# Down-projection phase: gate-weight, residual and gain loads moved to the sync queue in pinned program order, with a new gate-weight schedule

A Trainium2 kernel in Tile, reviewed for correctness before it was run.

## The reference

~~~python
import numpy as np
import jax, jax.numpy as jnp
from jax import lax
D_MODEL = 1024
BATCH = 1
SEQ = 1024
DEPTH = 1
PLE_DIM = 256
NSA_HEADS = 8
NSA_GROUPS = 2
NSA_HPG = NSA_HEADS // NSA_GROUPS
HEAD_DIM = 64
CMP_LEN = 32
CMP_STRIDE = 16
CMP_HIDDEN = 256
SEL_LEN = 64
SEL_TOP = 16
WINDOW = 512
Q_BLOCK = 128
FORCE_SCORE = 1e4
CONV_CH = 512
CONV_WIDTH = 31
D_FF = 2816
FFN_CONV_WIDTH = 3
EPS = 1e-6
NEG = -1e30
NSA_Q = NSA_HEADS * HEAD_DIM
NSA_KV = 3 * 2 * NSA_GROUPS * HEAD_DIM
NSA_GATE = 3 * NSA_HEADS
CONV_IN = 2 * CONV_CH
MERGE = 2 * D_MODEL
N_IN = NSA_Q + NSA_KV + NSA_GATE + CONV_IN + MERGE
IN_SPLITS = (NSA_Q, NSA_Q + NSA_KV, NSA_Q + NSA_KV + NSA_GATE, NSA_Q + NSA_KV + NSA_GATE + CONV_IN)
kernel_name = "hybrid_nsa_conformer_convffn_ple"
def rmsnorm(x, g):
    xf = x.astype(jnp.float32)
    y = xf * lax.rsqrt(jnp.mean(xf * xf, axis=-1, keepdims=True) + EPS)
    return (y * g.astype(jnp.float32)).astype(x.dtype)
def layernorm(x, g, b):
    xf = x.astype(jnp.float32)
    mu = jnp.mean(xf, axis=-1, keepdims=True)
    xc = xf - mu
    y = xc * lax.rsqrt(jnp.mean(xc * xc, axis=-1, keepdims=True) + EPS)
    return (y * g.astype(jnp.float32) + b.astype(jnp.float32)).astype(x.dtype)
def causal_dwconv(x, w, b):
    k = w.shape[0]
    c = x.shape[-1]
    y = lax.conv_general_dilated(x, w[:, None, :].astype(x.dtype), window_strides=(1,),
                                 padding=((k - 1, 0),), dimension_numbers=('NWC', 'WIO', 'NWC'),
                                 feature_group_count=c)
    return y + b
def masked_softmax(logits, mask):
    logits = jnp.where(mask, logits.astype(jnp.float32), NEG)
    return jnp.where(mask, jax.nn.softmax(logits, axis=-1), 0.0)
def compress(kv, pos, w1, w2):
    s = kv.shape[2]
    n_cmp = (s - CMP_LEN) // CMP_STRIDE + 1
    idx = np.arange(n_cmp)[:, None] * CMP_STRIDE + np.arange(CMP_LEN)[None, :]
    blocks = kv[:, :, idx] + pos
    flat = blocks.reshape(blocks.shape[0], blocks.shape[1], n_cmp, CMP_LEN * HEAD_DIM)
    return jax.nn.gelu(flat @ w1) @ w2
def cmp_to_sel_matrix(n_cmp, n_sel):
    c0 = np.arange(n_cmp) * CMP_STRIDE
    j0 = np.arange(n_sel) * SEL_LEN
    lo = np.maximum(c0[:, None], j0[None, :])
    hi = np.minimum(c0[:, None] + CMP_LEN, j0[None, :] + SEL_LEN)
    return (np.maximum(hi - lo, 0) / CMP_LEN).astype(np.float32)
def nsa_attention(q, kc, vc, ks, vs, kw, vw):
    b, g, hg, s, dh = q.shape
    scale = dh ** -0.5
    n_cmp = kc.shape[2]
    n_sel = s // SEL_LEN
    top = min(SEL_TOP, n_sel)
    cmp_end = jnp.arange(n_cmp) * CMP_STRIDE + CMP_LEN - 1
    sel_map = jnp.asarray(cmp_to_sel_matrix(n_cmp, n_sel))
    ks_blk = ks.reshape(b, g, n_sel, SEL_LEN, dh)
    vs_blk = vs.reshape(b, g, n_sel, SEL_LEN, dh)
    kw_pad = jnp.pad(kw, ((0, 0), (0, 0), (WINDOW, 0), (0, 0)))
    vw_pad = jnp.pad(vw, ((0, 0), (0, 0), (WINDOW, 0), (0, 0)))
    bi = jnp.arange(b)[:, None, None, None]
    gi = jnp.arange(g)[None, :, None, None]
    jsel = jnp.arange(n_sel)
    def query_block(qb_idx):
        t0 = qb_idx * Q_BLOCK
        qb = lax.dynamic_slice_in_dim(q, t0, Q_BLOCK, axis=3) * scale
        t = t0 + jnp.arange(Q_BLOCK)
        lc = jnp.einsum('bghqd,bgcd->bghqc', qb, kc)
        pc = masked_softmax(lc, cmp_end[None, :] <= t[:, None])
        o_c = jnp.einsum('bghqc,bgcd->bghqd', pc.astype(vc.dtype), vc)
        imp = jnp.einsum('bghqc,cj->bgqj', pc, sel_map)
        cur = (t // SEL_LEN)[:, None]
        forced = (jsel[None, :] == 0) | (jsel[None, :] == cur) | (jsel[None, :] == cur - 1)
        valid = jsel[None, :] <= cur
        imp = jnp.where(valid, jnp.where(forced, FORCE_SCORE, imp), NEG)
        _, sel_idx = lax.top_k(imp, top)
        kg = ks_blk[bi, gi, sel_idx]
        vg = vs_blk[bi, gi, sel_idx]
        ls = jnp.einsum('bghqd,bgqnkd->bghqnk', qb, kg).reshape(b, g, hg, Q_BLOCK, top * SEL_LEN)
        kpos = sel_idx[..., None] * SEL_LEN + jnp.arange(SEL_LEN)
        ms = (kpos <= t[None, None, :, None, None]).reshape(b, g, 1, Q_BLOCK, top * SEL_LEN)
        ps = masked_softmax(ls, ms).reshape(b, g, hg, Q_BLOCK, top, SEL_LEN)
        o_s = jnp.einsum('bghqnk,bgqnkd->bghqd', ps.astype(vg.dtype), vg)
        kwb = lax.dynamic_slice_in_dim(kw_pad, t0, WINDOW + Q_BLOCK, axis=2)
        vwb = lax.dynamic_slice_in_dim(vw_pad, t0, WINDOW + Q_BLOCK, axis=2)
        spos = t0 - WINDOW + jnp.arange(WINDOW + Q_BLOCK)
        dist = t[:, None] - spos[None, :]
        mw = (dist >= 0) & (dist < WINDOW) & (spos[None, :] >= 0)
        lw = jnp.einsum('bghqd,bgkd->bghqk', qb, kwb)
        pw = masked_softmax(lw, mw)
        o_w = jnp.einsum('bghqk,bgkd->bghqd', pw.astype(vwb.dtype), vwb)
        return (o_c, o_s, o_w)
    o_c, o_s, o_w = lax.map(query_block, jnp.arange(s // Q_BLOCK))
    def unblock(o):
        return jnp.transpose(o, (1, 2, 3, 0, 4, 5)).reshape(b, g, hg, s, dh)
    return (unblock(o_c), unblock(o_s), unblock(o_w))
def setup_inputs(seed: int = 0) -> dict:
    key = jax.random.key(seed)
    ks = jax.random.split(key, 32)
    f32 = jnp.float32
    def nrm(k, shape, fan_in):
        return jax.random.normal(k, shape, f32) * (fan_in ** -0.5)
    def gain(k, shape):
        return 1.0 + 0.05 * jax.random.normal(k, shape, f32)
    def small(k, shape):
        return 0.02 * jax.random.normal(k, shape, f32)
    L = DEPTH
    return {
        "x": jax.random.normal(ks[0], (BATCH, SEQ, D_MODEL), f32),
        "p": jax.random.normal(ks[1], (DEPTH, BATCH, SEQ, PLE_DIM), f32),
        "g_mix": gain(ks[2], (L, D_MODEL)),
        "w_in": nrm(ks[3], (L, D_MODEL, N_IN), D_MODEL),
        "cmp_pos_k": small(ks[4], (L, CMP_LEN, HEAD_DIM)),
        "cmp_pos_v": small(ks[5], (L, CMP_LEN, HEAD_DIM)),
        "w_cmp_k1": nrm(ks[6], (L, CMP_LEN * HEAD_DIM, CMP_HIDDEN), CMP_LEN * HEAD_DIM),
        "w_cmp_k2": nrm(ks[7], (L, CMP_HIDDEN, HEAD_DIM), CMP_HIDDEN),
        "w_cmp_v1": nrm(ks[8], (L, CMP_LEN * HEAD_DIM, CMP_HIDDEN), CMP_LEN * HEAD_DIM),
        "w_cmp_v2": nrm(ks[9], (L, CMP_HIDDEN, HEAD_DIM), CMP_HIDDEN),
        "w_o_nsa": nrm(ks[10], (L, NSA_Q, D_MODEL), NSA_Q),
        "conv_w": nrm(ks[11], (L, CONV_WIDTH, CONV_CH), CONV_WIDTH),
        "conv_b": small(ks[12], (L, CONV_CH)),
        "conv_ln_g": gain(ks[13], (L, CONV_CH)),
        "conv_ln_b": small(ks[14], (L, CONV_CH)),
        "w_conv_out": nrm(ks[15], (L, CONV_CH, D_MODEL), CONV_CH),
        "b_conv_out": small(ks[16], (L, D_MODEL)),
        "w_out": nrm(ks[17], (L, D_MODEL, D_MODEL), D_MODEL),
        "g_ffn": gain(ks[18], (L, D_MODEL)),
        "w_up": nrm(ks[19], (L, D_MODEL, 2 * D_FF), D_MODEL),
        "ffn_conv_w": nrm(ks[20], (L, FFN_CONV_WIDTH, 2 * D_FF), FFN_CONV_WIDTH),
        "ffn_conv_b": small(ks[21], (L, 2 * D_FF)),
        "w_down": nrm(ks[22], (L, D_FF, D_MODEL), D_FF),
        "g_ple": gain(ks[23], (L, D_MODEL)),
        "w_ple_gate": nrm(ks[24], (L, D_MODEL, D_MODEL), D_MODEL),
        "w_ple": nrm(ks[25], (L, PLE_DIM, D_MODEL), PLE_DIM),
        "g_final": gain(ks[26], (D_MODEL,)),
    }
def reference(x, p, g_mix, w_in, cmp_pos_k, cmp_pos_v, w_cmp_k1, w_cmp_k2, w_cmp_v1, w_cmp_v2,
              w_o_nsa, conv_w, conv_b, conv_ln_g, conv_ln_b, w_conv_out, b_conv_out, w_out,
              g_ffn, w_up, ffn_conv_w, ffn_conv_b, w_down, g_ple, w_ple_gate, w_ple, g_final):
    b, s, _ = x.shape
    h = x
    for i in range(DEPTH):
        u = rmsnorm(h, g_mix[i])
        z = u @ w_in[i]
        zq, zkv, zg, zc, zm = jnp.split(z, IN_SPLITS, axis=-1)
        q = jnp.transpose(zq.reshape(b, s, NSA_GROUPS, NSA_HPG, HEAD_DIM), (0, 2, 3, 1, 4))
        kv = jnp.transpose(zkv.reshape(b, s, 6, NSA_GROUPS, HEAD_DIM), (2, 0, 3, 1, 4))
        kc = compress(kv[0], cmp_pos_k[i], w_cmp_k1[i], w_cmp_k2[i])
        vc = compress(kv[1], cmp_pos_v[i], w_cmp_v1[i], w_cmp_v2[i])
        o_c, o_s, o_w = nsa_attention(q, kc, vc, kv[2], kv[3], kv[4], kv[5])
        gates = jnp.transpose(jax.nn.sigmoid(zg.reshape(b, s, 3, NSA_GROUPS, NSA_HPG)),
                              (2, 0, 3, 4, 1))[..., None]
        o = gates[0] * o_c + gates[1] * o_s + gates[2] * o_w
        o = jnp.transpose(o, (0, 3, 1, 2, 4)).reshape(b, s, NSA_Q)
        y_a = o @ w_o_nsa[i]
        c_val, c_gate = jnp.split(zc, 2, axis=-1)
        c = c_val * jax.nn.sigmoid(c_gate)
        c = causal_dwconv(c, conv_w[i], conv_b[i])
        c = jax.nn.silu(layernorm(c, conv_ln_g[i], conv_ln_b[i]))
        y_b = c @ w_conv_out[i] + b_conv_out[i]
        ga, gb = jnp.split(jax.nn.sigmoid(zm), 2, axis=-1)
        h = h + (ga * y_a + gb * y_b) @ w_out[i]
        v = rmsnorm(h, g_ffn[i]) @ w_up[i]
        v = causal_dwconv(v, ffn_conv_w[i], ffn_conv_b[i])
        v_gate, v_val = jnp.split(v, 2, axis=-1)
        h = h + (jax.nn.gelu(v_gate) * v_val) @ w_down[i]
        gate = jax.nn.sigmoid(rmsnorm(h, g_ple[i]) @ w_ple_gate[i])
        h = h + gate * (p[i] @ w_ple[i])
    return rmsnorm(h, g_final)
_drawn_inputs = setup_inputs
def setup_inputs(seed=0):
    import zlib
    import numpy as np
    out = dict(_drawn_inputs(seed))
    spreads = {}
    factors = {'g_mix': 2.765,
     'cmp_pos_k': 23.535,
     'cmp_pos_v': 23.793,
     'conv_b': 4.653,
     'conv_ln_g': 2.965,
     'conv_ln_b': 8.0,
     'b_conv_out': 5.347,
     'ffn_conv_b': 3.941,
     'g_ple': 28.101}
    for name, (base, spread) in spreads.items():
        noise = np.random.default_rng([zlib.crc32(name.encode()), seed]).standard_normal(out[name].shape)
        drawn = base * np.exp(spread * noise) if base else spread * noise
        out[name] = __import__('jax').numpy.asarray(drawn.astype(out[name].dtype))
    for name, factor in factors.items():
        out[name] = (out[name] * factor).astype(out[name].dtype)
    return out
~~~

## The kernel before

This version passed the check below.

Parts that the change does not touch are left out, as marked.

~~~python
from contextlib import ExitStack
import numpy as np
import concourse.bass as bass
import concourse.tile as tile
from concourse import mybir
from concourse._compat import with_exitstack
from concourse.masks import make_identity
F32 = mybir.dt.float32
F32R = mybir.dt.float32r
AF = mybir.ActivationFunctionType
ALU = mybir.AluOpType
AX = mybir.AxisListType
T = 1024
D = 1024
NF = 22
NEG = -1e30
EPS = 1e-6
C_CW = 0
C_CB = C_CW + 4 * 31
C_BO = C_CB + 4
C_FW = C_BO + 8
C_FB = C_FW + 44 * 3
C_PK = C_FB + 44
C_PV = C_PK + 16
C_GM = C_PV + 16
C_N = C_GM + 8
@with_exitstack
def tile_hybrid_block(ctx: ExitStack, tc: tile.TileContext, a: dict, out: bass.AP):
    nc = tc.nc
    PS = bass.MemoryType.PSUM
    const = ctx.enter_context(tc.tile_pool(name="const", bufs=1))
    small = ctx.enter_context(tc.tile_pool(name="small", bufs=4))
    wp = ctx.enter_context(tc.tile_pool(name="wp", bufs=2))
    dp = ctx.enter_context(tc.tile_pool(name="dp", bufs=1, space=bass.MemoryType.DRAM))
    cnt = [0]
    def nm(s):
        cnt[0] += 1
        return f"{s}{cnt[0]}"
    class Pool:
        def __init__(self, name, bufs, **kw):
            self.stack = ExitStack()
            self.pool = self.stack.enter_context(tc.tile_pool(name=name, bufs=bufs, reuse_waits="tile", **kw))
        def __call__(self, shape, tag, dt=F32, **kw):
            return self.pool.tile(shape, dt, tag=tag, name=nm(tag), **kw)
        def close(self):
            self.stack.close()
    def weave(*lists):
        items = []
        for li, (l, lo, hi) in enumerate(lists):
            for j, f in enumerate(l):
                items.append((lo + (hi - lo) * (j + 0.5) / len(l), li, f))
        for _, _, f in sorted(items, key=lambda x: x[:2]):
            f()
    cv = const.tile([128, C_N], F32, name="cv")
    ident = const.tile([128, 128], F32, name="ident")
    make_identity(nc, ident)
    nhalf = const.tile([128, 32], F32, name="nhalf")[:, 0:1]
    nc.gpsimd.memset(nhalf, -0.5)
    order, pools = [], {"wp": wp}
    raws, made, raw_of, pair_of = [], [], {}, {}
    ahead = [2]
    lo_eng = [nc.vector]
    def w_fetch():
        while order and len(raws) < ahead[0]:
            key, src, n, pl, th, tl = order.pop(0)
            raw = wp.tile([128, n], F32, tag="wr", bufs=3, name=nm("wr"))
            nc.sync.dma_start(raw if len(src.shape) == 2 else raw.rearrange("p (c n) -> p c n", c=src.shape[1]), src)
            raws.append((key, raw, n, pl, th, tl))
    def w_split(after=None, before=None):
        w_fetch()
        if raws and raws[0][3] in pools:
            key, raw, n, pl, th, tl = raws.pop(0)
            hi = pools[pl].tile([128, n], F32R, tag=th, name=nm("wh"))
            lo = pools[pl].tile([128, n], F32R, tag=tl, name=nm("wl"))
            if before is not None:
                nc.gpsimd.tensor_copy(hi[:, 0:1], before)
            nc.scalar.activation(hi, raw, AF.Copy)
            if after is not None:
                nc.gpsimd.tensor_copy(lo.rearrange("p (c n) -> p c n", n=512)[:, :, 0], after.to_broadcast([128, n // 512]))
            for c0 in range(0, n, 512):
                cs = slice(c0, min(c0 + 512, n))
                lo_eng[0].tensor_tensor(lo[:, cs], raw[:, cs], hi[:, cs], op=ALU.subtract)
            raw_of[key] = raw
            made.append((key, (hi, lo)))
    def w_get(key):
        while not made:
            assert order or raws, key
            w_split()
        k, w = made.pop(0)
        assert k == key, (k, key)
        return w
    def add_w(key, src, n, pl="wp", th="wh", tl="wl"):
# ... lines 93 to 99 left out
    NDENSE, NFILL = 8, 6
# ... lines 101 to 104 left out
    for c in [4] + gate_chunks[:2] + [5] + gate_chunks[2:NDENSE] + [6, 7]:
        add_z(c)
    for j, (k0, nk) in enumerate(((0, 3), (3, 3), (6, 2))):
        add_w(("v", j), a["w_v"][:, 280 * k0:280 * (k0 + nk)], 280 * nk, "qo", "q", "q")
    for c in [0, 1] + gate_chunks[NDENSE:NDENSE + NFILL] + [2, 3] + gate_chunks[NDENSE + NFILL:]:
        add_z(c)
    EARLY, NE = (3,), 4
# ... lines 112 to 123 left out
    LATE = [j for j in range(4) if j not in EARLY]
# ... lines 125 to 134 left out
    def mm3(outs, wh, wl, movs, first, last):
        for j, (mh, ml) in enumerate(movs):
            mm(outs[j], wh, mh, first, False)
            mm(outs[j], wh, ml, False, False)
        for j, (mh, ml) in enumerate(movs):
            mm(outs[j], wl, mh, False, last)
    def rms_a(xt, gb, un):
        ss = small.tile([128, 1], F32, tag="ss", name=nm("ss"))
        nc.scalar.activation(un, xt, AF.Square, accum_out=ss)
        ms = small.tile([128, 1], F32, tag="ms", name=nm("ms"))
        nc.vector.tensor_scalar(ms, ss, 1.0 / D, EPS, op0=ALU.mult, op1=ALU.add)
        rs = small.tile([128, 1], F32, tag="rs", name=nm("rs"))
# ... lines 147 to 162 left out
    def bcast_row(pl, tag, idx, **kw):
        g = pl([128, D], tag, **kw)
        nc.scalar.dma_start(g, a["gains"][idx:idx + 1, :].partition_broadcast(128))
        return g
    def half_tiles(pl, tag, n):
        return [(pl([128, 2, 512], tag, F32R), pl([128, 2, 512], tag, F32R)) for _ in range(n)]
    gt_d = dp.tile([16, 128, T], F32, name="gt_d")
    bp_d = dp.tile([8, 128, T], F32, name="bp_d")
    pw_d = dp.tile([8, 128, D], F32, name="pw_d")
    kv_d = dp.tile([6, 128, T], F32, name="kv_d")
    y_d = dp.tile([8, 128, 512], F32, name="y_d")
    h_d = dp.tile([8, 128, D], F32, name="h_d")
    a_d = dp.tile([8, NF // 2, 128, 512], F32, name="a_d")
    o_d = dp.tile([4, 128, T], F32, name="o_d")
# ... lines 177 to 188 left out
    def a_load(i):
        xs[i] = s2([128, D])
        nc.sync.dma_start(xs[i], a["x"][i * 128:(i + 1) * 128, :])
    def a_norm(i):
        ss = small.tile([128, 1], F32, tag="ss", name=nm("ss"))
        nc.scalar.activation(sq, xs[i], AF.Square, accum_out=ss)
        ms = small.tile([128, 1], F32, tag="ms", name=nm("ms"))
        nc.vector.tensor_scalar(ms, ss, 1.0 / D, EPS, op0=ALU.mult, op1=ALU.add)
        rs = small.tile([128, 1], F32, tag="rs", name=nm("rs"))
# ... lines 198 to 205 left out
    def a_out(th, pt, k):
        hi, lo = u[th][k // 2]
        g = cv[:, C_GM + k:C_GM + k + 1]
        nc.scalar.activation(hi[:, k % 2], pt, AF.Copy, scale=g)
        nc.vector.scalar_tensor_tensor(lo[:, k % 2], pt, g, hi[:, k % 2], op0=ALU.mult, op1=ALU.subtract)
    def zsteps(z, w, th, nk=8, src=None, split=1):
        wh, wl = w
# ... lines 213 to 239 left out
    HS = [slice(0, 512), slice(512, 1024)]
    acc = []
    TAPS = 0.9
# ... lines 243 to 260 left out
    for i in range(4):
        a_load(i)
    nc.sync.dma_start(cv, a["cvec"])
    w_fetch()
    for i in range(4, 8):
# ... lines 266 to 342 left out
    def cmp_w(which):
        cmp["w", which] = [s2([128, 4, 256]) for _ in range(4)]
        for q4 in range(4):
            nc.sync.dma_start(cmp["w", which][q4], a["w_cmp1"][which, q4])
    def cmp_h(which):
        e = cmp[which]
        w2 = cmp["w2", which] = s2([128, 2, 128])
        nc.sync.dma_start(w2, a["w_cmp2"][which])
        hp = tt_()
        for q4 in range(4):
# ... lines 353 to 358 left out
        hb = small.tile([128, 2], F32, tag="hb", name=nm("hb"))
# ... lines 360 to 369 left out
    def cmp_o(which):
        x1, w2 = cmp[which], cmp["w2", which]
        op = tt_()
        if which == 0:
            for hh in range(2):
                mm(op[:, 0:126], w2[:, hh], x1[:, hh], hh == 0, hh == 1)
            for g in range(2):
                src = op[:, 63 * g:63 * g + 63]
                nc.scalar.activation(kcs[:, g, 0, 0:63], src, AF.Copy, scale=0.5)
                nc.vector.scalar_tensor_tensor(kcs[:, g, 1, 0:63], src, 0.5, kcs[:, g, 0, 0:63],
                                               op0=ALU.mult, op1=ALU.subtract)
        else:
            for g in range(2):
# ... lines 383 to 385 left out
            for g in range(2):
                src = op[0:63, 64 * g:64 * g + 64]
                for par in range(2):
                    vd = vcz[64 * par:64 * par + 63, par, g]
                    nc.scalar.activation(vd[:, 0:64], src, AF.Copy, scale=0.5)
                    nc.vector.scalar_tensor_tensor(vd[:, 64:128], src, 0.5, vd[:, 0:64],
                                                   op0=ALU.mult, op1=ALU.subtract)
    def cmp_z(which):
        z, st = zchunk(4 + which)
# ... lines 395 to 402 left out
    side = {1: [lambda: cmp_h(0)], 3: [lambda: cmp_h(1), lambda: cmp_o(0)], 5: [lambda: cmp_o(1)]}
    for j, c in enumerate(gate_chunks[:NDENSE]):
        if j == 2:
            cmp_z(1)
# ... lines 407 to 410 left out
    for r in range(2):
        nc.scalar.dma_start(lnp[:, r], a["ln"][r:r + 1, :].partition_broadcast(128))
    def ln_a(i):
        drain(len(bg))
# ... lines 415 to 417 left out
        st = small.tile([128, 6], F32, tag="st", name=nm("st"))
        nc.vector.bn_stats(st, pt)
        mv = small.tile([128, 2], F32, tag="mv", name=nm("mv"))
        nc.vector.bn_aggr(mv, st)
        ms = small.tile([128, 1], F32, tag="ms", name=nm("ms"))
        nc.vector.tensor_scalar(ms, mv[:, 1:2], EPS, None, op0=ALU.add)
        rs = small.tile([128, 1], F32, tag="rs", name=nm("rs"))
        nc.gpsimd.tensor_tensor(rs, ms, nhalf, op=ALU.pow)
        y = s2([128, 2, 512])
        y0, y1 = y[:, 0], y[:, 1]
        nc.vector.tensor_scalar(y0, pt, mv[:, 0:1], rs, op0=ALU.subtract, op1=ALU.mult)
        nc.gpsimd.tensor_tensor(y0, y0, lnp[:, 0], op=ALU.mult)
        nc.gpsimd.tensor_tensor(y0, y0, lnp[:, 1], op=ALU.add)
# ... lines 431 to 433 left out
    KS, KW, V = {}, {}, {}
# ... lines 435 to 440 left out
    for br in range(2):
# ... lines 442 to 445 left out
        for th in range(2):
            for g in range(2):
                src = z[th][64 * g:64 * g + 64]
                off = 64 if br == 0 and g == 0 else 0
                KK = KS[g] if br == 0 else KW[g]
# ... lines 451 to 455 left out
        for p in range(2):
            nc.sync.dma_start(kv_d[2 * br + p], (KS, KW)[br][1][p].bitcast(F32))
    wv = []
    for j, nk in enumerate((3, 3, 2)):
        hi, lo = w_get(("v", j))
        for k in range(nk):
# ... lines 462 to 485 left out
    for p in range(2):
        nc.sync.dma_start(kv_d[4 + p], V[1][p].rearrange("p a b d -> p (a b d)").bitcast(F32))
    Q = [[None] * 4 for _ in range(2)]
    def q_end(c, z):
# ... lines 490 to 520 left out
    O = [[None] * 4 for _ in range(2)]
    obank, cbank = {}, {}
    LAG = 3
# ... lines 524 to 550 left out
    def qk_steps(un):
        i, g = un.i, un.g
        KK = KS[g] if un.br == 1 else KW[g]
        th, t0 = i // 4, 128 * (i % 4)
        def step(h, si):
# ... lines 556 to 563 left out
            S = un.S[:, h]
# ... lines 565 to 592 left out
    NAHEAD = 2
# ... lines 594 to 596 left out
    def soft_steps(un):
# ... lines 598 to 611 left out
        def c_sub():
            C, cmx = cbank[i]
            nc.gpsimd.tensor_tensor(C, C, cmx.unsqueeze(2).to_broadcast([128, 4, 64]), op=ALU.subtract)
            nc.scalar.activation(C, C, AF.Exp)
        def c_norm():
# ... lines 617 to 628 left out
    def av_steps(un):
# ... lines 630 to 633 left out
        def bstep(b):
# ... lines 635 to 638 left out
            pt = tt_()
            for x, blk in enumerate(blks):
                for h in range(2):
                    nc.tensor.transpose(pt[:, 256 * x + 128 * h:256 * x + 128 * h + 128],
                                        un.S[:, h, 128 * blk:128 * blk + 128], ident)
            P = at([128, 2, 512], "P", F32R, bufs=4)
            split_psum(P[:, 0, 0:n], P[:, 1, 0:n], pt[:, 0:n])
            def f():
# ... lines 647 to 651 left out
                ob = obank[i][:, 256 * hp:256 * hp + 256]
                for x, blk in enumerate(blks):
                    sb = un.k0 // 128 + blk
                    v = V[g][sb // 4][:, sb % 4, un.br - 1]
# ... lines 656 to 661 left out
        def cstep():
            C, _ = cbank.pop(i)
# ... lines 664 to 667 left out
            P = at([128, 2, 512], "P", F32R, bufs=4)
# ... lines 669 to 680 left out
    def fin(i, g):
# ... lines 682 to 689 left out
        for pr in range(2):
# ... lines 691 to 693 left out
            nc.scalar.activation(ot[:, 0, t0:t0 + 128], o[:, pr], AF.Copy)
            nc.gpsimd.tensor_tensor(ot[:, 1, t0:t0 + 128], o[:, pr], ot[:, 0, t0:t0 + 128], op=ALU.subtract)
            if i % 4 == 3 and g == 0:
                nc.sync.dma_start(o_d[2 * th + pr], ot.rearrange("p a t -> p (a t)").bitcast(F32))
    WA, WB, WC = 0.5, 3, 0.1
    QK, SM = 3, 2
    def attention(g, pre, fill, tail=()):
# ... lines 701 to 708 left out
        due, done = 0.0, 0.0
        for n, un in enumerate(units):
            lists = [(av_steps(un), 0, 1)]
            if n + QK < nu:
# ... lines 713 to 783 left out
    def ln_b0(q, t=None):
        t = t or at([128, 2, 512], "t", bufs=3)
        for r in range(2):
            hold["y", 2 * q + r] = t[:, r]
            nc.sync.dma_start(t[:, r], y_d[2 * q + r])
    def ln_b1(i):
        if i % 4 == 0:
# ... lines 791 to 794 left out
    def yb_fill(c):
        st = {}
        def step(k):
            if k == 0:
                st["t"] = at([128, T], "t", bufs=3)
                nc.sync.dma_start(st["t"], gt_d[8 + c])
                w = w_half("co", c)
                st["z"] = [tt_(), tt_()]
                st["s"] = zsteps(st["z"], w, (0, 1), nk=4, src=c2, split=0 if c % 2 == 0 else -1)
            st["s"].pop(0)()
            if k == 3:
                t, ys = st["t"], at([128, T], "t", bufs=3)
                for h in range(2):
                    nc.scalar.activation(ys[:, HS[h]], st["z"][h], AF.Identity, bias=cv[:, C_BO + c:C_BO + c + 1],
                                         scale=0.5)
                    nc.vector.scalar_tensor_tensor(t[:, HS[h]], t[:, HS[h]], 1.0, ys[:, HS[h]],
                                                   op0=ALU.add, op1=ALU.mult)
                nc.sync.dma_start(bp_d[c], t)
        return [(1.3, lambda k=k: step(k)) for k in range(4)]
    def pw_steps(j, tag):
        th, n = divmod(j, 2)
        def step(i):
# ... lines 817 to 830 left out
            nc.scalar.activation(o, ps, AF.Copy)
            nc.sync.dma_start(pw_d[4 * th + i, :, HS[n]], o)
        return [lambda i=i: step(i) for i in range(4)]
    fill1 = [f for c in gate_chunks[NDENSE + NFILL:] for f in gate_fill(c)]
# ... lines 835 to 851 left out
    mq = []
    M, W, t2o, s1o, s2o, ops_o, pair_o = [None] * 8, [[None] * 4 for _ in range(2)], {}, {}, {}, {}, []
    SEQO = [(op, k) for op in (1, 2, 6, 5, 3, 7, 4) for k in range(4)]
    def s_(k):
# ... lines 856 to 859 left out
    def w_tile(tag, dt=F32R):
        t = wp.tile([128, 1024], dt, tag=tag, name=nm(tag))
        return t[:, HS[0]], t[:, HS[1]]
    def o_load(q):
        n, k = divmod(q, 4)
        W[n][k] = mw([128, 1024], "w")
        nc.sync.dma_start(W[n][k], a["w_ot"][n, k])
    def blocks(k):
        (a11, a21), (a12, a22) = ([M[2 * k + j][:, HS[h]] for h in range(2)] for j in range(2))
        (b11, b21), (b12, b22) = ([None if W[n][k] is None else W[n][k][:, HS[h]] for h in range(2)] for n in range(2))
        return a11, a21, a12, a22, b11, b21, b12, b22
    def o_s(k):
        a11, a21, _, a22 = blocks(k)[:4]
        s1o[k], s2o[k] = s_(k), s_(k)
        nc.vector.tensor_tensor(s1o[k], a21, a22, op=ALU.add)
        nc.vector.tensor_tensor(s2o[k], s1o[k], a11, op=ALU.subtract)
    def o_t(k):
        b11, _, b12, b22 = blocks(k)[4:]
        t2o[k] = mq[0]([128, 512], "t2", bufs=4)
        nc.vector.tensor_tensor(b11, b12, b11, op=ALU.subtract)
        nc.vector.tensor_tensor(t2o[k], b22, b11, op=ALU.subtract)
        nc.vector.tensor_tensor(b12, b22, b12, op=ALU.subtract)
    def o_prep(m):
        if m >= len(SEQO):
# ... lines 884 to 886 left out
        V = nc.vector
        if op == 3:
            V.tensor_tensor(s2o[k], a12, s2o[k], op=ALU.subtract)
        elif op == 7:
            V.tensor_tensor(a21, a11, a21, op=ALU.subtract)
        elif op == 4:
            V.tensor_tensor(b21, b21, t2o[k], op=ALU.subtract)
        x, b = {1: (a11, b11), 2: (a12, b21), 6: (s2o.get(k), t2o.get(k)), 5: (s1o.get(k), b11), 3: (s2o.get(k), b22),
                7: (a21, b12), 4: (a22, b21)}[op]
# ... lines 896 to 902 left out
        nc.scalar.activation(bh, b, AF.Copy)
        nc.vector.tensor_tensor(bl, b, bh, op=ALU.subtract)
        nc.scalar.activation(ah, x, AF.Copy)
        nc.vector.tensor_tensor(al, x, ah, op=ALU.subtract)
        ops_o[m] = (ah, al, bh, bl)
    def ya_steps(z, w, th, split=0):
        wh, wl = w
# ... lines 910 to 917 left out
    for c in range(8):
        ta = cx([128, T], "p")
        nc.sync.dma_start(ta, gt_d[c])
        o_load(c)
        z = [tt_(), tt_()]
# ... lines 923 to 944 left out
    H = [None] * 8
    gffn = f4()
    nc.scalar.dma_start(gffn, a["gains"][1:2, :].partition_broadcast(128))
    ob = {}
    def o_mm(ms, i):
        for m in ms:
# ... lines 951 to 954 left out
            z = ob[name, i]
            ah, al, bh, bl = ops_o[m]
            ts_ = slice(128 * i, 128 * i + 128)
            mm(z, ah[:, ts_], bh, first and k == 0, False)
# ... lines 959 to 963 left out
    SUMS = {1: ("A", True, 0, 0), 2: ("E", True, 0, 0), 6: ("A", False, 0, 1), 5: ("E", True, 1, 1),
# ... lines 965 to 967 left out
    TO = {}
    nun = {}
    def norm_a(i):
        nun[i] = f4()
        rms_a(H[i], gffn, nun[i])
        nc.sync.dma_start(h_d[i], H[i])
    def put(op, i, src):
        c0 = 128 * (i % 4)
        hi, lo = TO[op]
        hi, lo = hi[:, :, c0:c0 + 128], lo[:, :, c0:c0 + 128]
        src = src.rearrange("p (k t) -> p k t", k=4) if len(src.shape) == 2 else src
        nc.scalar.activation(hi, src, AF.Copy)
        nc.vector.tensor_tensor(lo, src, hi, op=ALU.subtract)
    def put_dma(op, i, src):
        c0 = 128 * (i % 4)
        hi, lo = TO[op]
        hi, lo = hi[:, :, c0:c0 + 128], lo[:, :, c0:c0 + 128]
        nc.scalar.activation(hi, src, AF.Copy)
        nc.scalar.activation(lo, hi, AF.Copy, scale=-1.0)
        nc.gpsimd.dma_start(lo, src, accum_op=ALU.add)
    def norm_b(i, b):
        put(1 + b, i, tr4(nun[i][:, HS[b]]))
    def norm_c(i):
        c0 = 128 * (i % 4)
        cs = slice(c0, c0 + 128)
        p1 = tt_().rearrange("p (k t) -> p k t", k=4)
        for k in range(4):
            nc.tensor.matmul(p1[:, k], nun[i][:, 128 * k:128 * k + 128], ident, start=k == 0, stop=k == 3,
                             is_transpose=True, skip_group_check=True)
        p2 = tr4(nun[i][:, HS[1]])
        def f3():
            return gA([128, 4, 128], "S", bufs=10)
        t3 = f3()
        nc.scalar.activation(t3, p1, AF.Copy)
        for part in TO[1]:
            mm(p1, nid, part[:, :, cs], False, part is TO[1][1])
        t1 = f3()
        nc.scalar.activation(t1, p1, AF.Copy)
        put(5, i, p1)
        t2 = f3()
        nc.vector.tensor_tensor(t2, p2, t1, op=ALU.subtract)
        put(6, i, t2)
        nc.vector.tensor_tensor(t3, p2, t3, op=ALU.subtract)
        put(7, i, t3)
        put(3, i, p2)
        p4 = tt_().rearrange("p (k t) -> p k t", k=4)
        for part in TO[2]:
            mm(p4, pid, part[:, :, cs], part is TO[2][0], part is TO[2][1])
        t4 = f3()
        nc.vector.tensor_tensor(t4, p4, t2, op=ALU.subtract)
        put_dma(4, i, t4)
    def o_steps(lo, hi):
        def step(m):
            op, k = SEQO[m]
            o_prep(m + 2)
            if m < 4 or 8 <= m < 12:
                i = m if m < 4 else m - 4
                H[i] = f4()
                nc.gpsimd.tensor_copy(H[i][:, 0:1], ops_o[m][0].bitcast(F32)[:, 0:1])
                nc.gpsimd.dma_start(H[i], a["x"][128 * i:128 * i + 128, :])
            if 3 <= m < 7:
                o_t(m - 3)
            if op == 4:
                if k == 0:
                    pools["wu"] = wp
                if k == 2:
                    w_split()
                if k == 3:
                    for i in range(4):
                        o_mm([m - 3, m - 2, m - 1, m], i)
                        if i < 3:
                            norm_a(4 + i)
            elif k == 3:
                for i in range(4):
                    o_mm([m - 1, m], i)
            elif k < 2:
                for i in range(4):
                    o_mm([m], i)
        return [lambda m=m: step(m) for m in range(lo, hi)]
    for m in range(2):
        o_prep(m)
    o_s(3)
    weave((o_steps(0, 20), 0, 1), ([f for j in LATE for f in pw_steps(j, 0)], 0, 0.7))
    pp.close()
    gA4 = Pool("gA4", 4, side="right")
    for op in (1, 2):
        TO[op] = pair(gA4)
    weave((o_steps(20, 28), 0, 1),
          ([f for i in range(4) for f in (lambda i=i: norm_a(i), lambda i=i: norm_b(i, 0), lambda i=i: norm_b(i, 1))],
           0, 0.8))
    mq[0].close()
    me.close()
    mw.close()
    mp.close()
    gB = Pool("gB", 10)
    gA = Pool("gA", 1)
    pn = gA([128, 512], "pn", F32R)
    pid, nid = pn[:, 0:128], pn[:, 128:256]
    nc.scalar.activation(pid, ident, AF.Copy)
    nc.scalar.activation(nid, ident, AF.Copy, scale=-1.0)
    for op in (6, 5, 7, 3, 4):
        TO[op] = pair(gB)
    ORDER = (1, 2, 6, 5, 7, 3, 4)
    WS, vraw, graw, sums = {}, {}, {}, {}
    zg, zv, bank = {}, {}, {}
    def v_load(j):
        if j < NE:
            graw[j] = f4()
            nc.sync.dma_start(graw[j], a["w_up"][j])
        vraw[j] = f4()
        nc.sync.dma_start(vraw[j], a["w_up"][NF + j])
    def gen(j, op):
        if op == 1:
# ... lines 1081 to 1088 left out
        else:
            src = f2() if op != 5 else None
            if op == 6:
                s1 = f2()
                sums[j] = (s1, src)
                nc.vector.tensor_tensor(s1, a21, a22, op=ALU.add)
                nc.vector.tensor_tensor(src, s1, a11, op=ALU.subtract)
            elif op == 5:
                src = sums[j][0]
            elif op == 7:
                nc.vector.tensor_tensor(src, a11, a21, op=ALU.subtract)
            elif op == 3:
                nc.vector.tensor_tensor(src, a12, sums[j][1], op=ALU.subtract)
        hi, lo = gA([128, 512], "S", F32R, bufs=10), gA([128, 512], "S", F32R, bufs=10)
        nc.scalar.activation(hi, src, AF.Copy)
        nc.vector.tensor_tensor(lo, src, hi, op=ALU.subtract)
        WS[j, op] = (hi, lo)
    def prod(j, op):
# ... lines 1107 to 1114 left out
            sl = slice(128 * k, 128 * k + 128)
            mm(z, wh[:, sl], th[:, k], first and k == 0, False)
            mm(z, wh[:, sl], tl[:, k], False, False)
            mm(z, wl[:, sl], th[:, k], False, k == 3)
        if op == 1:
            zg[j] = f4()
        if op == 5:
            zv[j] = f4()
        d = (zg if op in (1, 2, 6, 3) else zv)[j][:, HS[op not in (1, 2, 4)]]
        if op in (1, 6, 5, 4):
            nc.scalar.activation(d, z, AF.Copy)
        else:
            nc.vector.tensor_add(d, z, d)
        if op == 4:
            conv_g(j)
        if op == 5:
            conv_v(j - 1)
    def conv_g(j):
        o = conv3(j, zg[j])
        nc.scalar.activation(o, o, AF.Gelu_apprx_tanh)
        zg[j] = o
    def conv_v(j):
        if j >= 0:
            o = conv3(NF + j, zv[j])
            (nc.gpsimd if j < NF - 1 else nc.vector).tensor_tensor(o, zg[j], o, op=ALU.mult)
            spill(j, o, nc.scalar if j < NF - 1 else nc.gpsimd)
    even = {}
    def spill(j, o, q):
        k = j // 2
        o0, o1 = o[:, HS[0]], o[:, HS[1]]
        if j % 2 == 0:
            even[k] = o
            q.dma_start(a_d[1, k], o0)
            return
        e0, e1 = even[k][:, HS[0]], even[k][:, HS[1]]
        q.dma_start(a_d[2, k], o0)
        q.dma_start(a_d[4, k], o1)
        s1, s2, s4 = f2(), f2(), f2()
        nc.vector.tensor_tensor(s1, e1, o1, op=ALU.add)
        nc.vector.tensor_tensor(e1, e0, e1, op=ALU.subtract)
        nc.vector.tensor_tensor(s2, s1, e0, op=ALU.subtract)
        nc.vector.tensor_tensor(s4, o0, s2, op=ALU.subtract)
        for op, t in ((5, s1), (7, e1), (6, s2), (3, s4)):
            q.dma_start(a_d[op, k], t)
    def conv3(c, z):
        o = f4()
        wc = C_FW + 3 * c
        nc.scalar.activation(o, z, AF.Identity, bias=cv[:, C_FB + c:C_FB + c + 1], scale=cv[:, wc + 2:wc + 3])
        nc.vector.scalar_tensor_tensor(o[:, 1:], z[:, :T - 1], cv[:, wc + 1:wc + 2], o[:, 1:],
                                       op0=ALU.mult, op1=ALU.add)
        nc.vector.scalar_tensor_tensor(o[:, 2:], z[:, :T - 2], cv[:, wc:wc + 1], o[:, 2:],
                                       op0=ALU.mult, op1=ALU.add)
        return o
    PG = {m: q for q, m in enumerate([*range(22, 31, 2), *range(34, 43, 2), 45, 47, 49, 51, 57, 60])}
    vp = []
    NK = NF // 2
    SEQ = [(op, k) for op in (1, 2, 6, 5, 3, 7, 4) for k in range(NK)]
    raw_a, raw_b, raw_c, ops_a, ops_b, t1, t2, t3 = ({} for _ in range(8))
    pair_b, wg, wgr = [], {}, {}
    def v_():
        return vp[0]([128, 512], "v")
    def load(src):
        r = gd([128, 512], "r", bufs=10)
        nc.sync.dma_start(r, src)
        return r
    def a_tile():
        return gd([128, 512], "a", F32R)
    def d_load(m):
        if m >= len(SEQ):
            return
        op, k = SEQ[m]
        raw_a[m] = load(a_d[op, k])
        be, bo = a["w_dn"][2 * k], a["w_dn"][2 * k + 1]
        if op == 1:
            raw_b[m] = load(be[:, HS[0]])
        elif op == 2:
            raw_b[m] = load(bo[:, HS[0]])
            raw_c[m] = load(be[:, HS[1]])
        elif op == 6:
            raw_b[m] = load(bo[:, HS[1]])
        elif op == 3:
            raw_b[m] = load(bo[:, HS[1]])
        elif op == 4:
            raw_b[m] = load(bo[:, HS[0]])
    def h_load(m):
        if m + 7 in PG:
            q = PG[m + 7]
            wgr[q] = f2()
            late(wgr[q], m + 1)
            nc.gpsimd.dma_start(wgr[q], a["w_pg"][q % 8][:, HS[q // 8]])
        op, k = SEQ[m]
        if op in (1, 6, 5, 4) and 4 <= k < 8:
            _, _, r, n = SUMS[op]
            i = 4 * r + k - 4
            if op in (1, 5):
                H[i] = f4()
            late(H[i][:, HS[n]], m)
            nc.gpsimd.dma_start(H[i][:, HS[n]], h_d[i, :, HS[n]])
    def late(t, m):
        nc.gpsimd.tensor_copy(t[:, 0:1], ops_a[m][0].bitcast(F32)[:, 0:1])
    def d_keep(m):
        k = SEQ[m][1]
        t1[k] = v_()
        nc.scalar.activation(t1[k], raw_c.pop(m), AF.Copy)
    def d_prep(m):
        if m >= len(SEQ):
            return
        op, k = SEQ[m]
        if m % 2 == 0:
            pair_b.extend(zip(w_tile("wh"), w_tile("wl")))
        hi, lo = pair_b.pop(0)
        if op == 5:
            b = t1.pop(k)
        elif op == 7:
            b = t3.pop(k)
        else:
            b = raw_b.pop(m)
        if op == 2:
            c, t3[k] = raw_c.pop(m), v_()
            nc.vector.tensor_sub(t1[k], c, t1[k])
            nc.scalar.activation(t3[k], c, AF.Copy)
        elif op == 6:
            t2[k] = v_()
            nc.vector.tensor_sub(t2[k], b, t1[k])
            b = t2[k]
        elif op == 3:
            nc.vector.tensor_sub(t3[k], b, t3[k])
        elif op == 4:
            nc.vector.tensor_sub(b, b, t2.pop(k))
        nc.scalar.activation(hi, b, AF.Copy)
        nc.vector.tensor_tensor(lo, b, hi, op=ALU.subtract)
        ops_b[m] = (hi, lo)
        x = raw_a.pop(m)
        hi, lo = a_tile(), a_tile()
        nc.scalar.activation(hi, x, AF.Copy)
        nc.vector.tensor_sub(lo, x, hi)
        ops_a[m] = (hi, lo)
        if op == 1:
            raw_c[m] = b
            if vp:
                d_keep(m)
        if m - 1 in PG:
            q = PG[m - 1]
            r = wgr.pop(q)
            hi, lo = vp[0]([128, 512], "v", F32R), vp[0]([128, 512], "v", F32R)
            nc.scalar.activation(hi, r, AF.Copy)
            nc.vector.tensor_tensor(lo, r, hi, op=ALU.subtract)
            wg[q] = (hi, lo)
    bk = {}
    early = [[lambda j=j: (gen(j, 1), gen(j, 2), prod(j, 1)), lambda j=j: prod(j, 2)] for j in range(NE)]
    early.insert(1, [f for j in EARLY for f in pw_steps(j, 1)])
    early = [f for l in early for f in l]
    prep = [f for i in range(4, 8) for f in (lambda i=i: i == 7 and norm_a(i), lambda i=i: norm_c(i))]
    prep.insert(7, lambda: v_load(0))
    prep.insert(8, lambda: gen(0, 6))
    weave((early, 0, 1), (prep, 0, 0.5))
    for op in ORDER[3:]:
        gen(0, op)
    for j in range(NF):
        if j + 1 < NF:
            v_load(j + 1)
        for op in ORDER:
            more = j + 1 < NF and (op > 2 or j + 1 >= NE)
            if op > 2 or j >= NE:
                prod(j, op)
            if j == NF - 1 and op == 2:
                gA4.close()
                gd = Pool("gd", 8, side="right")
                for m in range(6):
                    d_load(m)
                for m in range(4):
                    d_prep(m)
            if more:
                gen(j + 1, op)
    gA.close()
    gB.close()
    def d_mm(ms, i):
        for m in ms:
            op, k = SEQ[m]
            name, first, r, n = SUMS[op]
            if op in (1, 2) and k == 0:
                bk[name, i] = tt_()
            z = bk[name, i]
            (ah, al), (bh, bl) = ops_a[m], ops_b[m]
            ts_ = slice(128 * i, 128 * i + 128)
            mm(z, ah[:, ts_], bh, first and k == 0, False)
            mm(z, ah[:, ts_], bl, False, False)
            mm(z, al[:, ts_], bh, False, k == NK - 1)
            if k == NK - 1:
                hh = H[4 * r + i][:, HS[n]]
                nc.vector.tensor_add(hh, z, hh)
    nn = {}
    def n_a(i):
        nun[i] = wp.tile([128, D], F32, tag="wr", bufs=3, name=nm("un"))
        rms_a(H[i], gple, nun[i])
    def n_b(i):
        un = nun.pop(i)
        nn[i] = [vp[0]([128, 4, 128], "v", F32R) for _ in range(4)]
        for b in range(2):
            split_psum(nn[i][b], nn[i][2 + b], tr4(un[:, HS[b]]))
    vp.append(Pool("vp", 50))
    for m in range(4):
        d_keep(m)
    gple = gfin = None
    for m, (op, k) in enumerate(SEQ):
        if m > 0:
            d_load(m + 5)
            d_prep(m + 3)
            h_load(m)
        if m == 1:
            conv_v(NF - 1)
        if m == 4 * NK:
            gple, gfin = f4(), f4()
            for g, r in ((gple, 2), (gfin, 3)):
                late(g, m)
                nc.gpsimd.dma_start(g, a["gains"][r:r + 1, :].partition_broadcast(128))
        if k < NK - 2:
            for i in range(4):
                d_mm([m], i)
        elif k == NK - 1:
            for i in range(4):
                d_mm([m - 1, m], i)
                if op == 4 and i < 3:
                    n_b(i) if i < 2 else None
                    n_a(i + 2) if i < 2 else None
        if op == 7 and k in (2, 6):
            n_a(k // 4)
    def gate_out(i):
        nq = nn.pop(i)
        pw = [gd([128, 512], "r", bufs=10) for _ in range(2)]
        for n in range(2):
            nc.sync.dma_start(pw[n], pw_d[i, :, HS[n]])
        last = i == 7
        pieces = [(0, 512), (512, 768), (768, 1024)] if last else [(0, 512), (512, 1024)]
        z = [tt_() for _ in pieces]
        t = [gd([128, 512], "a") for _ in range(2)]
        ss = small.tile([128, 3], F32, tag="ss2", name=nm("ss"))
        fo = wp.tile([128, D], F32, tag="wh", name=nm("fo"))
        steps = []
        def prod(j, k):
            c0, c1 = pieces[j]
            zj = z[j][:, 0:c1 - c0]
            nh, nl = nq[k // 4][:, k % 4], nq[2 + k // 4][:, k % 4]
            wh, wl = (w[:, c0 % 512:(c1 - 1) % 512 + 1] for w in wg[8 * (c0 // 512) + k])
            mm(zj, nh, wh, k == 0, False)
            mm(zj, nh, wl, False, False)
            mm(zj, nl, wh, False, k == 7)
        def post(j):
            c0, c1 = pieces[j]
            n, ns, cs = c0 // 512, slice(c0, c1), slice(c0 % 512, (c1 - 1) % 512 + 1)
            tj = t[n][:, cs]
            nc.scalar.activation(tj, z[j][:, 0:c1 - c0], AF.Tanh, scale=0.5)
            nc.vector.scalar_tensor_tensor(tj, tj, 1.0, pw[n][:, cs], op0=ALU.add, op1=ALU.mult)
            nc.vector.scalar_tensor_tensor(H[i][:, ns], tj, 0.5, H[i][:, ns], op0=ALU.mult, op1=ALU.add)
            nc.scalar.activation(fo[:, ns], H[i][:, ns], AF.Square, accum_out=ss[:, j:j + 1])
            if last and j == 0:
                nc.gpsimd.tensor_tensor(H[i][:, ns], H[i][:, ns], gfin[:, ns], op=ALU.mult)
            if last and j == 1:
                nc.vector.tensor_add(ss[:, 0:1], ss[:, 0:1], ss[:, 1:2])
                nc.vector.tensor_scalar(ss[:, 0:1], ss[:, 0:1], 1.0 / D, EPS, op0=ALU.mult, op1=ALU.add)
        def end():
            m = len(pieces) - 1
            ms = small.tile([128, 1], F32, tag="ms", name=nm("ms"))
            if last:
                nc.vector.tensor_scalar(ms, ss[:, m:m + 1], 1.0 / D, ss[:, 0:1], op0=ALU.mult, op1=ALU.add)
            else:
                nc.vector.tensor_add(ms, ss[:, 0:1], ss[:, m:m + 1])
                nc.vector.tensor_scalar(ms, ms, 1.0 / D, EPS, op0=ALU.mult, op1=ALU.add)
            rs = small.tile([128, 1], F32, tag="rs", name=nm("rs"))
            nc.gpsimd.tensor_tensor(rs, ms, nhalf, op=ALU.pow)
            for n in range(2):
# ... lines 1386 to 1388 left out
                else:
                    nc.vector.scalar_tensor_tensor(fo[:, ns], H[i][:, ns], rs, gfin[:, ns],
                                                   op0=ALU.mult, op1=ALU.mult)
                (nc.scalar if last and n == 0 else nc.sync).dma_start(out[128 * i:128 * i + 128, ns], fo[:, ns])
        for j in range(len(pieces)):
            for k in range(8):
# ... lines 1395 to 1410 left out
def _pack(inp):
# ... lines 1412 to 1430 left out
    r["w_dn"] = f["w_down"].reshape(22, 128, 1024)
    r["w_pg"] = f["w_ple_gate"].reshape(8, 128, 1024)
    r["w_pl"] = f["w_ple"].reshape(2, 128, 2, 512).transpose(2, 1, 0, 3).reshape(2, 128, 1024)
    r["p_t"] = f["p"][0].T.reshape(2, 128, 2, 512).transpose(2, 1, 0, 3).reshape(2, 128, 1024)
    def col(v):
        return v.reshape(-1, 128).T
    r["cvec"] = np.concatenate([
# ... lines 1438 to 1442 left out
        col(f["g_mix"])], 1)
    r["gains"] = np.stack([f["g_mix"], f["g_ffn"], f["g_ple"], f["g_final"]])
    r["ln"] = np.stack([f["conv_ln_g"], f["conv_ln_b"]])
    return {k: np.ascontiguousarray(v) for k, v in r.items()}
def kernel(**inputs):
# ... lines 1448 to 1452 left out
    for name, arr in arrays.items():
        feed[f"in_{name}_dram"] = arr
        aps[name] = nc.dram_tensor(f"in_{name}_dram", arr.shape, mybir.dt.from_np(arr.dtype),
                                   kind="ExternalInput").ap()
    o = nc.dram_tensor("out_0_dram", (T, D), F32, kind="ExternalOutput").ap()
# ... lines 1458 to 1462 left out
~~~

## The change

The change takes most late loads off the GpSimd queue. Gate weights, three of the four residual quadrants and the two gain rows are now issued from `nc.sync`. A helper `pin` holds them in program order, replacing the one-column GpSimd copies that used to delay them. The gate-weight splits move to later, evenly spaced steps and are pinned too, and the one-column write that delays each `x` load moves to the scalar engine.

~~~diff
--- before.py
+++ after.py
@@ -35,8 +35,10 @@
     cnt = [0]
     def nm(s):
         cnt[0] += 1
         return f"{s}{cnt[0]}"
+    def pin(ins):
+        return tc.keep_in_program_order(ins)
     class Pool:
         def __init__(self, name, bufs, **kw):
             self.stack = ExitStack()
             self.pool = self.stack.enter_context(tc.tile_pool(name=name, bufs=bufs, reuse_waits="tile", **kw))
@@ -1022,9 +1024,9 @@
             o_prep(m + 2)
             if m < 4 or 8 <= m < 12:
                 i = m if m < 4 else m - 4
                 H[i] = f4()
-                nc.gpsimd.tensor_copy(H[i][:, 0:1], ops_o[m][0].bitcast(F32)[:, 0:1])
+                nc.scalar.activation(H[i][:, 0:1], ops_o[m][0].bitcast(F32)[:, 0:1], AF.Copy)
                 nc.gpsimd.dma_start(H[i], a["x"][128 * i:128 * i + 128, :])
             if 3 <= m < 7:
                 o_t(m - 3)
             if op == 4:
@@ -1164,9 +1166,9 @@
                                        op0=ALU.mult, op1=ALU.add)
         nc.vector.scalar_tensor_tensor(o[:, 2:], z[:, :T - 2], cv[:, wc:wc + 1], o[:, 2:],
                                        op0=ALU.mult, op1=ALU.add)
         return o
-    PG = {m: q for q, m in enumerate([*range(22, 31, 2), *range(34, 43, 2), 45, 47, 49, 51, 57, 60])}
+    PG = {m: q for q, m in enumerate([*range(30, 45, 2), *range(54, 69, 2)])}
     vp = []
     NK = NF // 2
     SEQ = [(op, k) for op in (1, 2, 6, 5, 3, 7, 4) for k in range(NK)]
     raw_a, raw_b, raw_c, ops_a, ops_b, t1, t2, t3 = ({} for _ in range(8))
@@ -1196,23 +1198,23 @@
             raw_b[m] = load(bo[:, HS[1]])
         elif op == 4:
             raw_b[m] = load(bo[:, HS[0]])
     def h_load(m):
-        if m + 7 in PG:
-            q = PG[m + 7]
+        if m + 6 in PG:
+            q = PG[m + 6]
             wgr[q] = f2()
-            late(wgr[q], m + 1)
-            nc.gpsimd.dma_start(wgr[q], a["w_pg"][q % 8][:, HS[q // 8]])
+            pin(nc.sync.dma_start(wgr[q], a["w_pg"][q % 8][:, HS[q // 8]]))
         op, k = SEQ[m]
         if op in (1, 6, 5, 4) and 4 <= k < 8:
             _, _, r, n = SUMS[op]
             i = 4 * r + k - 4
             if op in (1, 5):
                 H[i] = f4()
-            late(H[i][:, HS[n]], m)
-            nc.gpsimd.dma_start(H[i][:, HS[n]], h_d[i, :, HS[n]])
-    def late(t, m):
-        nc.gpsimd.tensor_copy(t[:, 0:1], ops_a[m][0].bitcast(F32)[:, 0:1])
+            if op == 1:
+                nc.gpsimd.tensor_copy(H[i][:, 0:1], ops_a[m][0].bitcast(F32)[:, 0:1])
+                nc.gpsimd.dma_start(H[i][:, HS[n]], h_d[i, :, HS[n]])
+            else:
+                pin(nc.sync.dma_start(H[i][:, HS[n]], h_d[i, :, HS[n]]))
     def d_keep(m):
         k = SEQ[m][1]
         t1[k] = v_()
         nc.scalar.activation(t1[k], raw_c.pop(m), AF.Copy)
@@ -1256,10 +1258,10 @@
         if m - 1 in PG:
             q = PG[m - 1]
             r = wgr.pop(q)
             hi, lo = vp[0]([128, 512], "v", F32R), vp[0]([128, 512], "v", F32R)
-            nc.scalar.activation(hi, r, AF.Copy)
-            nc.vector.tensor_tensor(lo, r, hi, op=ALU.subtract)
+            pin(nc.scalar.activation(hi, r, AF.Copy))
+            pin(nc.vector.tensor_tensor(lo, r, hi, op=ALU.subtract))
             wg[q] = (hi, lo)
     bk = {}
     early = [[lambda j=j: (gen(j, 1), gen(j, 2), prod(j, 1)), lambda j=j: prod(j, 2)] for j in range(NE)]
     early.insert(1, [f for j in EARLY for f in pw_steps(j, 1)])
@@ -1325,10 +1327,9 @@
             conv_v(NF - 1)
         if m == 4 * NK:
             gple, gfin = f4(), f4()
             for g, r in ((gple, 2), (gfin, 3)):
-                late(g, m)
-                nc.gpsimd.dma_start(g, a["gains"][r:r + 1, :].partition_broadcast(128))
+                pin(nc.sync.dma_start(g, a["gains"][r:r + 1, :].partition_broadcast(128)))
         if k < NK - 2:
             for i in range(4):
                 d_mm([m], i)
         elif k == NK - 1:
~~~

## The check

The check is the build for the chip, then a run in the instruction-level simulator with its race detector on. The run must end, and the outputs must be finite and agree with the reference within bounds. The ways it can end:

A. it passes
B. a data race: two accesses to the same memory (SBUF, PSUM or DRAM) that nothing orders, a PSUM bank conflict among them
C. a semaphore race: a wait that different increments can meet, or an increment or clear that is not ordered with a wait and can change what the wait sees
D. deadlock or hang: instructions wait on each other for ever, whether the build finds the cycle, the simulator stops, or the run times out
E. NaN or inf turns up in an output or on the way
F. wrong values: finite, but they differ from the reference by more than the check allows
G. a read of memory that was never written or still holds another tile's data, or an access out of bounds
H. the build refuses the kernel: no space, an operand or instruction that the hardware rules do not allow, or a check of the builder such as low-precision accumulation
I. the chip stops the program with an error

## The review, before the run

**Schedule indices.** `SEQ` has 7·11 = 77 entries. The new `PG` holds 30..44 and 54..68 in steps of two, which is 16 keys, so q covers 0..15. `h_load` fetches q at trip P−6. `d_prep(m + 3)` splits it when its argument is P+1, at trip P−2. The fetch therefore leads by four trips. The first fetch is at trip 24 and the last split is at trip 66, before `gate_out`. No `wgr.pop(q)` can miss, and every `wg[8 * n + k]` exists.

**`f2` slots.** At trip P−2 the split of q precedes the fetch of q+2, so two gate tiles are live. The old lead of five trips needed three. `spill` already holds three such tiles at once. Safe.

**`v` slots (50).** The live count is t1+t3+t2 plus two per gate chunk.
- At argument 33: 33+4 = 37.
- At 45: 22+16 = 38.
- From 55 to 69: at most 40.
- After `op` 4: 32, plus 8 for `n_b(0)` and `n_b(1)`.

All of these fit.

**Residual quadrants.** From the visible `SUMS` rows and the Winograd order, ops 1, 6, 5 and 4 are the first adds into their quadrants. Loads come at k = 4..7 and adds at k = 10. Op 5 allocates `H[4..7]` and fills the right half; op 4 fills the left. Both halves are written before any norm. Tile tracks DMA→`tensor_add` and the older `h_d` write→read. The DMA skill page says a shared queue does not order dependent DMAs, so this rests on Tile's semaphores, which it generates.

**Removed `late` copies.** They only delayed DMAs and supplied no data, since each DMA overwrote the column. A sync DMA as first writer of a reused tile already occurs in `v_load` and `load`. A `partition_broadcast` source on a hardware queue already occurs for `gffn`. Neither load casts or accumulates, so nothing needs GpSimd.

**`x` load.** `nc.scalar.activation(H[i][:, 0:1], ...)` reads `ops_o[m][0]`, already made by `o_prep`. The GpSimd DMA then overwrites the column, a tracked write-after-write across engines. Tile order for `H[i]` is unchanged.

**Deadlock, least trusted.** Strict program order is not feasible here.
- `wh` and `wl` have two slots, each serving two steps. At trip 31, `d_prep(34)` needs the tile of steps 30 and 31, but step 31 multiplies only at trip 32.
- At trip 32, `d_prep(35)` needs a ninth and tenth `a` tile out of eight while steps 31..34 hold all of them. It also carries pinned splits.
- Trip 54 with `d_prep(57)` repeats this.

The escape is that `d_mm(31)` and `d_mm(32)` run on TensorE first. Their operands were finished by `d_prep(32)` at trip 29. Their PSUM banks are already open, and none of these matmuls waits for the following `tensor_add`. Pins sit only on sync, scalar and vector, so with per-engine ordering the matmuls proceed and release the slots.

The sync pins do not block either. The preceding `d_load` needs at most nine `r` tiles of ten in plain order. At trip 32, only four are live even with step 34 delayed.

A pin that acted as a barrier across all engines would deadlock. At trip 27, for example, the pinned `H` load would stand between `d_prep(30)` and `d_mm(27)`. The name and its per-instruction use point to the per-engine meaning. The method is not shown elsewhere, so its existence and meaning remain the main doubt.

**n_a.** `n_a(0)` at trip 57 needs `gple`, loaded at trip 44, and `H[0]`, complete at trip 54. Both are earlier. `gple`, `gfin` and eight `H` tiles need the same `f4` slots as before.

**Numerics.** The values and the hi/lo splitting are unchanged. Only timing and issuing queues differ.

Chances: A 79%, B 3%, C 1%, D 8%, E 1%, F 2%, G 1%, H 4%, I 1%.

Forecast: A

## The result

The version passed the check. It also gave the right result on a Trainium2 chip.

## An earlier try

An earlier version of this change deadlocked:

~~~text
DeadlockException: Deadlock detected!
Tile wh1545_7957 (needed by I-7959, InstActivation from kernel.py::79) is waiting for a slot of tag 'p' of pool 'pp' (bufs=4); all of that tag's slots are held by wh1507_7798, wh1513_7812, wl1508_7799, wl1514_7813.
Tile t1547_7962 (needed by I-7963, InstMatmult from kernel.py::136) is waiting for a slot of tag 't' of pool 'ps1' (bufs=8); all of that tag's slots are held by t1503_7782, t1504_7786, t1505_7790, t1506_7794, t1540_7939, t1541_7943, t1542_7947, t1543_7951.
Tile wr1573_8112 (needed by I-8113, InstDMACopy from kernel.py::69) is waiting for a slot of tag 'wr' of pool 'wp' (bufs=3); all of that tag's slots are held by wr1509_7803, wr1512_7810, wr1544_7955.
Tile m1638_8461 (needed by I-8464, InstActivation from kernel.py::905) is waiting for a slot of tag 'm' of pool 'mp' (bufs=8); all of that tag's slots are held by m1442_7471, m1447_7505, m1455_7546, m1460_7580, m1468_7620, m1473_7654, m1480_7692, m1485_7726.
Tile x1614_8333 (needed by I-8337, InstTensorTensor from kernel.py::908) is waiting for a slot of tag 'x' of pool 'mq' (bufs=3); all of that tag's slots are held by x1603_8255, x1604_8256, x1613_8332.
[cut]
~~~

From that version to this one:

~~~diff
--- before.py
+++ after.py
@@ -1019,19 +1019,20 @@
         nc.vector.tensor_tensor(t4, p4, t2, op=ALU.subtract)
         put_dma(4, i, t4)
     def o_steps(lo, hi):
         def step(m):
             op, k = SEQO[m]
             o_prep(m + 2)
             if m < 4 or 8 <= m < 12:
                 i = m if m < 4 else m - 4
                 H[i] = f4()
-                pin(nc.sync.dma_start(H[i], a["x"][128 * i:128 * i + 128, :]))
+                nc.scalar.activation(H[i][:, 0:1], ops_o[m][0].bitcast(F32)[:, 0:1], AF.Copy)
+                nc.gpsimd.dma_start(H[i], a["x"][128 * i:128 * i + 128, :])
             if 3 <= m < 7:
                 o_t(m - 3)
             if op == 4:
                 if k == 0:
                     pools["wu"] = wp
                 if k == 2:
                     w_split()
                 if k == 3:
                     for i in range(4):
@@ -1160,19 +1161,19 @@
     def conv3(c, z):
         o = f4()
         wc = C_FW + 3 * c
         nc.scalar.activation(o, z, AF.Identity, bias=cv[:, C_FB + c:C_FB + c + 1], scale=cv[:, wc + 2:wc + 3])
         nc.vector.scalar_tensor_tensor(o[:, 1:], z[:, :T - 1], cv[:, wc + 1:wc + 2], o[:, 1:],
                                        op0=ALU.mult, op1=ALU.add)
         nc.vector.scalar_tensor_tensor(o[:, 2:], z[:, :T - 2], cv[:, wc:wc + 1], o[:, 2:],
                                        op0=ALU.mult, op1=ALU.add)
         return o
-    PG = {m: q for q, m in enumerate([*range(22, 31, 2), *range(34, 43, 2), 45, 47, 49, 51, 57, 60])}
+    PG = {m: q for q, m in enumerate([*range(30, 45, 2), *range(54, 69, 2)])}
     vp = []
     NK = NF // 2
     SEQ = [(op, k) for op in (1, 2, 6, 5, 3, 7, 4) for k in range(NK)]
     raw_a, raw_b, raw_c, ops_a, ops_b, t1, t2, t3 = ({} for _ in range(8))
     pair_b, wg, wgr = [], {}, {}
     def v_():
         return vp[0]([128, 512], "v")
     def load(src):
         r = gd([128, 512], "r", bufs=10)
@@ -1202,19 +1203,23 @@
             q = PG[m + 6]
             wgr[q] = f2()
             pin(nc.sync.dma_start(wgr[q], a["w_pg"][q % 8][:, HS[q // 8]]))
         op, k = SEQ[m]
         if op in (1, 6, 5, 4) and 4 <= k < 8:
             _, _, r, n = SUMS[op]
             i = 4 * r + k - 4
             if op in (1, 5):
                 H[i] = f4()
-            pin((nc.gpsimd if op == 1 else nc.sync).dma_start(H[i][:, HS[n]], h_d[i, :, HS[n]]))
+            if op == 1:
+                nc.gpsimd.tensor_copy(H[i][:, 0:1], ops_a[m][0].bitcast(F32)[:, 0:1])
+                nc.gpsimd.dma_start(H[i][:, HS[n]], h_d[i, :, HS[n]])
+            else:
+                pin(nc.sync.dma_start(H[i][:, HS[n]], h_d[i, :, HS[n]]))
     def d_keep(m):
         k = SEQ[m][1]
         t1[k] = v_()
         nc.scalar.activation(t1[k], raw_c.pop(m), AF.Copy)
     def d_prep(m):
         if m >= len(SEQ):
             return
         op, k = SEQ[m]
         if m % 2 == 0:
~~~

## Which parts matter

Each of these was run through the same check:

- the change without its part at lines 1211 to 1214 (from `late(H[i][:, HS[n]], m)`) of the kernel before: passed the check

## Why

**What was run.** The version passed the check and gave the right result on a chip. Keeping the old `late` fence and GpSimd queue for all residual loads also passed. An earlier try, with the `x` load pinned on sync, deadlocked. That try also had the old `PG` list and a pinned GpSimd load for op 1.

**The `x` load.** `H[i]` is first written by `nc.scalar.activation(H[i][:, 0:1], ops_o[m][0].bitcast(F32)[:, 0:1], AF.Copy)`. That reads an operand `o_prep` has already made, so the tile cannot take its slot before step m's operand exists. The GpSimd DMA then overwrites the column, and Tile orders the two writes.

The likely slip is to pin a bare sync load there, as the earlier try did. Its printed waiters include tags of `pp` and `mp`, pools closed before the down projection opens. Of the three edits between the versions, the `x` load is therefore the likeliest cause. It was not run alone. Tile names count up in code order, and each printed waiter comes after its holders. That alone does not rule out a cycle, since a holder's last reader can need a tile made later. The lines do not show what those readers wait for, so the closing link cannot be read from them.

**Pins against slots.** At trip 31, `d_prep(34)` needs a third `wh` tile of two. The tile of steps 30 and 31 is freed only by `d_mm([m - 1, m], i)` at trip 32. At trip 32, `d_prep(35)` needs `a` tiles while steps 31 to 34 hold all eight, and its split is pinned on scalar and vector. The products of steps 31 and 32 run on TensorE, which has no pin. Their operands come from trips 28 and 29, so they run ahead and free the slots. Trips 53 and 54 repeat this. By this count, a pin that stopped all engines would deadlock at trip 27: the pinned `H` load stands between `d_prep(30)` and `d_mm([27], i)`, and `d_prep(30)` needs the `wh` tile that product frees. The pass speaks against that reading of the builder call.

**Gate weights.** A fetch is issued at trip P−6, and the split comes at trip P−2, inside `d_prep`, before `h_load` of that trip. Two `wgr` tiles are live, where the old lead of five trips gave three. The last split is at trip 66, before `gate_out`. The `v` pool peaks near 40 of 50 in this loop; the old list reached 50 at `d_prep(52)`, with 22 tiles of `t2` and `t3` and 14 split chunks.

**Residual halves.** Loads come at k = 4 to 7, and `nc.vector.tensor_add(hh, z, hh)` at k = 10. Tile sees the read after write. The fence kept for op 1 writes `H[i][:, 0:1]`, which is right because op 1 has n = 0 and its own load covers that column. Copied into op 6, whose load fills only the right half, it would overwrite column 0 of a sum already formed (not run).

**Gains.** `gple` is loaded at trip 44 and first used by `n_a(0)` at trip 57.

**Not settled.** The pool sizes behind `f4` and `f2` are in lines left out, so that the slot demand fits rests on the pass. Whether the new `PG` list, or unpinning the op 1 load, was needed was not run separately.

## On a chip

A simulator pass alone leaves open how DMA completions fall in time. The Trainium skill's page "DMA: Bandwidth & Descriptors" says a shared queue or engine does not order one DMA's write against a later DMA, so against earlier DMAs' writes these loads rest on the completion semaphore. Here one right result on a Trainium2 chip is reported; how many runs were made is not shown.

## The review in hindsight

The review forecast A, and the result is A. The deciding step was "The escape is that `d_mm(31)` and `d_mm(32)` run on TensorE first", together with the count of `wh`, `wl` and `a` slots that made the escape necessary. Its remark that a barrier across all engines would deadlock at trip 27 turned the doubt about `pin` into something the run could decide. "They only delayed DMAs and supplied no data" agrees with the run that kept `late` and passed.

One gap remains. For the `x` load the review checked that the operand is already made and that the column is overwritten in a tracked order, and said "Tile order for `H[i]` is unchanged"; all of this holds, since the kernel before had the same write on GpSimd. It did not say what the one-column write does for slot timing. The earlier try, which lacked it and which the review had not seen, deadlocked. "need the same `f4` slots as before" compares demand but not when the slots are taken.

## What to carry to other kernels

When a load's delay is moved from a dummy data dependence to pinned program order, treat it as a question of slots: list which engines the pins hold, and check that the work which frees each slot, and the work that makes its operands, does not stand behind the waiting instruction on a held engine. Count tiles of each tag at every trip, above all where two steps' products are issued together, since preparation there runs furthest ahead of the release. A one-column write that carries no data may still set when a tile takes its slot. An earlier form with a bare pinned load in place of that write deadlocked, though other edits differed too.
